# A change to a kernel

A Trainium2 kernel in Tile. Each change is traced through the code before it is run; then its result is given, and at the end why.

## The inputs

From the reference program:

~~~python
D_MODEL = 1024
BATCH = 1
SEQ = 1024
DEPTH = 1
NSA_HEADS = 8
NSA_KV_GROUPS = 2
NSA_HPG = NSA_HEADS // NSA_KV_GROUPS
NSA_HEAD_DIM = 64
N_NSA_BRANCH = 3
CMP_LEN = 32
CMP_STRIDE = 16
CMP_HIDDEN = 128
SLC_LEN = 64
SLC_TOPK = 16
WINDOW = 512
Q_BLOCK = 128
FORCE_SCORE = 1.0e4
GLA_HEADS = 4
GLA_DK = 64
GLA_DV = 128
GLA_GATE_RANK = 16
GLA_GATE_TAU = 16.0
GLA_CHUNK = 64
ROPE_THETA = 500000.0
ROPE_DIM = NSA_HEAD_DIM // 4
D_FF = (8 * D_MODEL + 3 * 256 - 1) // (3 * 256) * 256
EPS = 1e-6
NEG_INF = -1e30
NSA_Q_COLS = NSA_HEADS * NSA_HEAD_DIM
NSA_KV_COLS = N_NSA_BRANCH * 2 * NSA_KV_GROUPS * NSA_HEAD_DIM
NSA_GATE_COLS = NSA_HEADS * N_NSA_BRANCH
GLA_QK_COLS = GLA_HEADS * GLA_DK
GLA_V_COLS = GLA_HEADS * GLA_DV
MERGE_COLS = 2 * D_MODEL
IN_COLS = NSA_Q_COLS + NSA_KV_COLS + NSA_GATE_COLS + 2 * GLA_QK_COLS + 2 * GLA_V_COLS + GLA_GATE_RANK + MERGE_COLS
kernel_name = 'hybrid_nsa_gla_gated_merge_block'
_drawn_inputs = setup_inputs
def setup_inputs(seed: int = 0) -> dict:
    key = jax.random.key(seed)
    ks = jax.random.split(key, 20)
    L = DEPTH
    def nrm(k, shape, scale):
        return jax.random.normal(k, shape, jnp.float32) * scale
    flat_blk = CMP_LEN * NSA_HEAD_DIM
    return {
        'x': nrm(ks[0], (BATCH, SEQ, D_MODEL), 1.0),
        'norm_mix': 1.0 + nrm(ks[1], (L, D_MODEL), 0.02),
        'w_in': nrm(ks[2], (L, D_MODEL, IN_COLS), D_MODEL ** -0.5),
        'cmp_pe_k': nrm(ks[3], (L, CMP_LEN, NSA_HEAD_DIM), 0.1),
        'cmp_pe_v': nrm(ks[4], (L, CMP_LEN, NSA_HEAD_DIM), 0.1),
        'cmp_k_w1': nrm(ks[5], (L, flat_blk, CMP_HIDDEN), flat_blk ** -0.5),
        'cmp_k_w2': nrm(ks[6], (L, CMP_HIDDEN, NSA_HEAD_DIM), CMP_HIDDEN ** -0.5),
        'cmp_v_w1': nrm(ks[7], (L, flat_blk, CMP_HIDDEN), flat_blk ** -0.5),
        'cmp_v_w2': nrm(ks[8], (L, CMP_HIDDEN, NSA_HEAD_DIM), CMP_HIDDEN ** -0.5),
        'gla_gate_w2': nrm(ks[9], (L, GLA_GATE_RANK, GLA_QK_COLS), GLA_GATE_RANK ** -0.5),
        'gla_gate_b': nrm(ks[10], (L, GLA_QK_COLS), 0.1),
        'gla_norm': 1.0 + nrm(ks[11], (L, GLA_DV), 0.02),
        'w_up_nsa': nrm(ks[12], (L, NSA_Q_COLS, D_MODEL), NSA_Q_COLS ** -0.5),
        'w_up_gla': nrm(ks[13], (L, GLA_V_COLS, D_MODEL), GLA_V_COLS ** -0.5),
        'w_out': nrm(ks[14], (L, D_MODEL, D_MODEL), D_MODEL ** -0.5),
        'norm_ffn': 1.0 + nrm(ks[15], (L, D_MODEL), 0.02),
        'w_ffn_gate': nrm(ks[16], (L, D_MODEL, D_FF), D_MODEL ** -0.5),
        'w_ffn_up': nrm(ks[17], (L, D_MODEL, D_FF), D_MODEL ** -0.5),
        'w_ffn_down': nrm(ks[18], (L, D_FF, D_MODEL), D_FF ** -0.5),
        'norm_final': 1.0 + nrm(ks[19], (D_MODEL,), 0.02),
    }
def setup_inputs(seed=0):
    import zlib
    import numpy as np
    out = dict(_drawn_inputs(seed))
    spreads = {}
    factors = {'norm_mix': 3.578,
     'cmp_pe_k': 8.0,
     'cmp_pe_v': 20.92,
     'gla_gate_b': 3.536,
     'gla_norm': 7.603,
     'norm_ffn': 11.771,
     'norm_final': 8.021}
    for name, (base, spread) in spreads.items():
        noise = np.random.default_rng([zlib.crc32(name.encode()), seed]).standard_normal(out[name].shape)
        drawn = base * np.exp(spread * noise) if base else spread * noise
        out[name] = jnp.asarray(drawn.astype(out[name].dtype))
    for name, factor in factors.items():
        out[name] = (out[name] * factor).astype(out[name].dtype)
    return out
~~~

## The kernel

This version passes the check below. Parts that the changes do not touch are left out, as marked.

~~~python
from collections import deque
from contextlib import ExitStack
import numpy as np
import concourse.bass as bass
import concourse.tile as tile
from concourse import mybir
from concourse._compat import with_exitstack
F32 = mybir.dt.float32
F32R = mybir.dt.float32r
BF = mybir.dt.bfloat16
U8 = mybir.dt.uint8
AF = mybir.ActivationFunctionType
OP = mybir.AluOpType
# ... lines 14 to 24 left out
NP, MH = NF // 2, NM // 2
# ... lines 26 to 65 left out
class Fill:
# ... lines 67 to 78 left out
    def cost(self):
        return sum(c for c, _ in self.q)
# ... lines 81 to 90 left out
class Plan:
    def __init__(self, brs, fill, unit):
        self.fill, self.unit = fill, unit
        self.t, self.free = 0.0, dict(A=0.0, D=0.0, P=0.0)
# ... lines 95 to 99 left out
        self.prep = deque()
        self.known = {}
        seen = None
        for b in brs:
            if (b.g, b.i) != seen:
                seen = (b.g, b.i)
                self.prep.append((*seen, len(self.scores)))
            for fn, n in b.scores():
                self.scores.append((b, fn, n))
            b.ready = None
            ts = b.turns()
            for k, (fn, n) in enumerate(ts):
                self.turns.append((b, fn, n, k == len(ts) - 1))
        n = len(self.scores)
        self.prep = deque((g, i, n - k) for g, i, k in self.prep)
# ... lines 115 to 117 left out
    def prepare(self):
        u = self.prep.popleft()[:2]
        self.unit(*u)
        t = self.on("D", self.t, 600.0)
        t = self.on("P", t, 2300.0)
        t = self.on("A", t + COPIED, 600.0)
        self.known[u] = self.on("P", t, 1300.0)
    def score_at(self):
# ... lines 126 to 129 left out
        if self.prep and len(self.scores) <= self.prep[0][2] + PREP:
# ... lines 131 to 135 left out
    def score(self):
# ... lines 137 to 149 left out
        self.s.append((u if b.br else t) + LAT)
# ... lines 151 to 162 left out
    def turn(self):
# ... lines 164 to 169 left out
        self.tb.append(t + LAT)
        self.tb.sort()
        self.pend.append((t + LAT, later, n, b, last))
        if last and b.br:
            self.p += [self.t + LAT] * (1 if b.nkb <= PAIR else 2)
    def value_at(self):
        if not self.pend:
            return None
        t, _, _, b, _ = self.pend[0]
        return max(t, self.o) if b.br == 0 and b.j == 0 else t
    def value(self):
        _, later, n, b, last = self.pend.popleft()
# ... lines 182 to 185 left out
    def run(self):
        ops = dict(T=(self.turn_at, self.turn), S=(self.score_at, self.score), P=(self.value_at, self.value))
# ... lines 188 to 206 left out
def layer_kernel(ctx, tc, a, outT):
    nc = tc.nc
    V, S, P, PE, SP = nc.vector, nc.scalar, nc.gpsimd, nc.tensor, nc.sync
# ... lines 210 to 213 left out
    wpool = tc.alloc_tile_pool(name="wp", bufs=1)
# ... lines 215 to 241 left out
    def big(nm, dt=F32, shape=(1024,)):
        return sb.tile([128, *shape], dt, name=nm, tag="c", bufs=NBIG)
    def prob(nm, dt=F32, shape=(1024,)):
        return sb.tile([128, *shape], dt, name=nm, tag="p", bufs=4)
    def row(nm, dt=F32, shape=(1024,)):
        return rows.tile([128, *shape], dt, name=nm, tag="h", bufs=2 * NK)
    def mid(nm, dt=F32, shape=(512,)):
        return cur["pool"].tile([128, *shape], dt, name=nm, tag=cur["tag"], bufs=cur["bufs"])
    def small(nm, dt=F32, shape=(256,)):
        return sb.tile([128, *shape], dt, name=nm, tag="e", bufs=NSMALL)
    def tiny(nm, n, bufs=2):
        return sb.tile([128, n], F32, name=nm, bufs=bufs)
    def f(ap):
        return ap.bitcast(F32)
# ... lines 256 to 272 left out
    def load_consts():
# ... lines 274 to 279 left out
        P.memset(f(w2b), 0.0)
        for o in (0, 32):
            V.tensor_copy(w2b[o:o + 17, :], t[0:17, :])
        V.tensor_tensor(w2b[64:81, :], t[0:17, :], f(w2b[0:17, :]), OP.subtract)
# ... lines 284 to 290 left out
    def part(src, wh, wl, eng=None, wf=None, dma=SP.dma_start):
        n = src.shape[1]
        wf = (wpool.tile([128, 512], F32, name="wf", bufs=3) if wf is None else wf)[:, :n]
        dma(wf, src)
        S.activation(wh, wf, AF.Copy)
        (eng or V).tensor_tensor(wl, wf, f(wh), OP.subtract)
    def raw_half(src, o, dma=SP.dma_start):
        n = min(4, src.shape[1] - o)
        wf = wpool.tile([128, 512], F32, name="wf", bufs=3)[:, :128 * n]
        dma(wf, src[:, o:o + n, :].rearrange("p a b -> p (a b)"))
        return wf, n
    def half_parts(wf, n):
        wh = wpool.tile([128, 4, 128], F32R, name="wh", bufs=3)
        wl = wpool.tile([128, 4, 128], F32R, name="wl", bufs=3)
        th, tl = [t[:, :n, :].rearrange("p a b -> p (a b)") for t in (wh, wl)]
        S.activation(th, wf, AF.Copy)
        P.tensor_tensor(tl, wf, f(th), OP.subtract)
        return wh, wl
    def half_weights(src, o, dma=SP.dma_start):
        return half_parts(*raw_half(src, o, dma))
    def three(ps, wh, wl, xh, xl, first, last):
        PE.matmul(ps, wh, xh, start=first, stop=False)
        PE.matmul(ps, wh, xl, start=False, stop=False)
        PE.matmul(ps, wl, xh, start=False, stop=last)
    def dense(jobs, two=True, per=1, ready=None):
        w, out = dict(ready or {}), []
        todo = deque((n, o) for n, job in enumerate(jobs) for o in range(0, job[0].shape[1], 4) if (n, o) not in w)
        raw = deque()
        def fetch():
            if todo:
                n, o = todo.popleft()
                raw.append(((n, o), raw_half(jobs[n][0], o)))
# ... lines 323 to 329 left out
        def at(n):
            def getw(k):
                wh, wl = w[n, k // 4 * 4]
                return wh[:, k % 4, :], wl[:, k % 4, :]
            return getw
        out += [(0.0, load if i >= len(w) else lambda: None) for i in range(3)]
        for n in range(len(jobs)):
# ... lines 337 to 342 left out
            out.append((0.0, load))
        return out
    def products(getw, bank, xh, xl, w0, evac, fine=False):
        st, out, n = {}, [], len(xh)
        def at(k, i):
            if k + i == 0:
                st["p"] = bank()
            wh, wl = getw(w0 + k)
            w, x = ((wh, xh[k]), (wh, xl[k]), (wl, xh[k]))[i]
# ... lines 352 to 355 left out
        for k in range(n):
            if fine:
                out += [(216.0, lambda k=k, i=i: at(k, i)) for i in range(3)]
            else:
                out.append((648.0, lambda k=k: [at(k, i) for i in range(3)][2]))
# ... lines 361 to 370 left out
        S.activation(q, q, AF.Exp, scale=-0.5)
        V.tensor_mul(v, v, q)
        V.tensor_mul(v, v, q)
        V.scalar_tensor_tensor(r, v, 1.5, q, op0=OP.add, op1=OP.mult)
    def diagonals(r):
        n, part, out = r.shape[1], r, []
        for i in range(2):
# ... lines 378 to 382 left out
            out.append(dg.rearrange("p a b -> p (a b)"))
# ... lines 384 to 390 left out
    def log_exp():
        tc.keep_in_program_order(S.preload_act_table_set("natural_log_exp_and_others"))
# ... lines 393 to 395 left out
    def log_sigmoid(out, z, before=None):
# ... lines 397 to 399 left out
        S.activation(out, out, AF.Exp, scale=-1.0)
        S.activation(out, out, AF.Ln, bias=1.0)
        V.scalar_tensor_tensor(out, z, 0.0, out, op0=OP.min, op1=OP.subtract)
# ... lines 403 to 417 left out
    def load(dst, src, fn=None):
        tc.keep_in_program_order(fn() if fn else SP.dma_start(dst, src))
    for k in range(NK):
# ... lines 421 to 424 left out
        wh, wl = wh2[:, k % 2, :384], wl2[:, k % 2, :384]
        with tc.high_priority():
# ... lines 427 to 429 left out
            for hf in range(2):
                x, hi = xf[:, hs(hf)], th[:, hs(hf)]
                S.activation(hi, x, AF.Copy, scale=gains[:, 0, k:k + 1])
                if hf == 0 and k:
                    S.activation(wh, wf, AF.Copy)
                elif hf == 0:
                    V.tensor_copy(wh, wf)
                V.scalar_tensor_tensor(tl[:, hs(hf)], x, gains[:, 0, k:k + 1], f(hi), op0=OP.mult, op1=OP.subtract)
                if hf == 0:
                    if k < 2:
                        V.tensor_tensor(wl, wf, f(wh), OP.subtract)
                    else:
                        tc.keep_in_program_order(P.tensor_tensor(wl, wf, f(wh), OP.subtract))
            if 1 < k < NK - 2:
                tc.keep_in_program_order(P.tensor_add(ssq, ssq, sqs))
        w0.append((wh, wl))
# ... lines 446 to 451 left out
        hh.append(th)
        hl.append(tl)
# ... lines 454 to 467 left out
    for k in range(NK):
        wh, wl = w0[k]
        for hf in range(2):
            if k + hf == 0:
                for i, (w, x) in enumerate(((wh, hhf), (wh, hlf), (wl, hhf))):
# ... lines 473 to 475 left out
            for m in range(3):
                three(acc[2 * m + hf], wh[:, bs(m)], wl[:, bs(m)], hhf[hf][k], hlf[hf][k], k == 0, k == NK - 1)
    for n in range(2):
        S.activation(dst[n], acc[n], AF.Copy)
    for hf in range(2):
        tc.keep_in_program_order(S.activation(ssh[:, hs(hf)], ssq[:, hs(hf)], AF.Copy))
        V.tensor_tensor(ssl[:, hs(hf)], ssq[:, hs(hf)], f(ssh[:, hs(hf)]), OP.subtract)
# ... lines 483 to 503 left out
    P.memset(kc, 0.0)
    vc = [[mcst.tile([128, 128], F32R, name=f"vc{g}{o}") for o in range(2)] for g in range(NG)]
    def compress_job(kv):
        d = {}
        def fetch():
            d["w1"] = [big("w1", shape=(8, 128)) for _ in range(2)]
# ... lines 510 to 514 left out
        fetches.append(fetch)
# ... lines 516 to 529 left out
        def hidden():
# ... lines 531 to 537 left out
            P.memset(hd, 0.0)
# ... lines 539 to 543 left out
        def second():
# ... lines 545 to 554 left out
            for g in range(NG):
                src = ps[0:64, 64 * g:64 * (g + 1)]
                for o, v in enumerate(vc[g]):
                    r = slice(64 * o, 64 * o + 64)
                    tc.keep_in_program_order(V.tensor_scalar(v, ident, 0.0, None, op0=OP.mult))
                    S.activation(v[r, 0:64], src, AF.Copy)
                    V.tensor_tensor(v[r, 64:128], src, f(v[r, 0:64]), OP.subtract)
# ... lines 562 to 566 left out
    def key_job(br):
        def evac(p, hf):
# ... lines 569 to 579 left out
            for g in range(NG):
                r, o = slice(64 * g, 64 * g + 64), slice(64 - 64 * g, 128 - 64 * g)
                k = ks[br][g]
                S.activation(k[r, hs(hf)], kt[r, :], AF.Copy)
                V.tensor_tensor(k[o, hs(hf)], kt[r, :], f(k[r, hs(hf)]), OP.subtract)
        return a["w_t"][6 + br], proj(evac)
    def token_weights(src, ncol, per):
        parts, t = [], {}
        def load(k):
# ... lines 589 to 591 left out
            wh, wl = [w[:, o:o + ncol] for w in t["w"]]
            part(src[:, k, :], wh, wl, wf=mid("wt") if ncol > NA else None)
            parts.append((wh, wl))
        return [(0.0, lambda k=k: [load(k), load(k + 1)]) for k in range(0, NK, 2)], parts
    def token_proj(parts, ncol, evac, after={}):
        for b in range(NB):
            ps = ps_t()[:, :ncol]
            for k, (wh, wl) in enumerate(parts):
                PE.matmul(ps, hh[k][:, bs(b)], wh, start=k == 0, stop=False)
                PE.matmul(ps, hh[k][:, bs(b)], wl, start=False, stop=False)
                PE.matmul(ps, hl[k][:, bs(b)], wh, start=False, stop=k == NK - 1)
            evac(ps, b, rtok[:, b:b + 1])
            for fn in after.get(b, []):
# ... lines 605 to 616 left out
    def evac_a(ps, b, rt):
# ... lines 618 to 621 left out
        S.activation(hi, src, AF.Copy, scale=rt)
        V.scalar_tensor_tensor(lo, src, rt, f(hi), op0=OP.mult, op1=OP.subtract)
    vgd = dr.tile([NB, 128, 512], F32, name="vgd")
    def evac_b(ps, b, rt):
        t = mid("vt")
        S.activation(t, ps, AF.Copy, scale=rt)
# ... lines 628 to 631 left out
    lrT = [small("lrT", F32R) for _ in range(4)]
    for t in lrT:
        for o in range(3):
            P.memset(f(t[32 * o:32 * o + 32, :]), float(o != 1))
    def turn_rank(p):
# ... lines 637 to 639 left out
        for o in (0, 64):
            S.activation(lrT[p][o:o + 16, :], ps[0:16, :256], AF.Copy)
        V.tensor_tensor(lrT[p][32:48, :], ps[0:16, :256], f(lrT[p][0:16, :]), OP.subtract)
    def decay(p):
# ... lines 644 to 648 left out
        S.activation(z, ps, AF.Copy)
        log_sigmoid(lsg[p].rearrange("p a b -> p (a b)"), z)
    st = [[mcst.tile([128, 256], F32, name=f"st{i}{j}") for j in range(2)] for i in range(2)]
    for i in range(2):
        for j in range(2):
            P.memset(st[i][j], 0.0)
# ... lines 655 to 658 left out
    for t in QZ:
        P.memset(t, 0.0)
    def gla_prep(c):
# ... lines 662 to 668 left out
        S.activation(cum.rearrange("p a b -> p (a b)"), ps[:, :256], AF.Copy)
# ... lines 670 to 672 left out
        xq = d["xq"] = [prob("xq", shape=(4, 2, 128)) for _ in range(2)]
        qz = QZ[c % 2]
        for o in range(2):
            r = slice(64 * o, 64 * o + 64)
            tc.keep_in_program_order(S.activation(qz[r, o], d["q"][r], AF.Copy))
        def lv(t, h):
            return t.rearrange("p a (n t) -> p a n t", t=2 * h)
        for g, n in ((0, 4), (1, NLV - 4)):
            for i in range(4 * g, 4 * g + n):
                h = LEVELS[i]
                v = lv(cum, h)
                P.tensor_tensor(lv(xx[g][:, i - 4 * g], h), v,
                                v[:, :, :, h - 1:h].to_broadcast([128, 2, 64 // h, 2 * h]), OP.subtract)
            S.activation(xx[g][:, :n], xx[g][:, :n], AF.Abs)
            S.activation(xx[g][:, :n], xx[g][:, :n], AF.Exp, scale=-1.0)
            for i in range(4 * g, 4 * g + n):
# ... lines 689 to 694 left out
                P.tensor_tensor(x[:, :, :, :h], x[:, :, :, :h], lv(d["k"], h)[:, :, :, :h], OP.mult)
# ... lines 696 to 724 left out
    def gla_out(c):
# ... lines 726 to 733 left out
        S.activation(ot.rearrange("p h t -> p (h t)"), po, AF.Copy)
# ... lines 735 to 737 left out
    def gla_turn(c):
# ... lines 739 to 743 left out
        turned["i"] = S.activation(kt.rearrange("p a b -> p (a b)"), ps[:, :256], AF.Copy)
# ... lines 745 to 755 left out
    after = {2: [lambda: turn_rank(0)], 3: [lambda: decay(0)], 4: [lambda: turn_rank(1)],
             5: [lambda: decay(1), lambda: gla_prep(0)]}
    token_proj(wa, NA, evac_a, after)
    gate = gz
    S.activation(gate, gz, AF.Exp, scale=-1.0)
    V.tensor_scalar(gate, gate, 1.0, None, op0=OP.add)
# ... lines 762 to 805 left out
    qr.append([big(f"qr1{h}", shape=(2, 512)) for h in range(2)])
    TZ, gated_in = {}, set()
    def r_job(h):
        def evac(p, hf):
# ... lines 810 to 813 left out
            P.tensor_tensor(t, t, e, OP.mult)
            gated_in.add((h, hf))
        return a["w_t"][12 + h], proj(evac)
    def squares(h, hf):
# ... lines 818 to 822 left out
        S.activation(qh, sq, AF.Copy)
        P.tensor_tensor(ql, sq, f(qh), OP.subtract)
# ... lines 825 to 828 left out
    for n, (h, hf) in enumerate(pieces):
        if n + 1 < len(pieces):
            ahead.append(squares(*pieces[n + 1]))
# ... lines 832 to 839 left out
        S.activation(nq, ps, AF.Ln, scale=-1.0, bias=eps)
        S.activation(nq, nq, AF.Exp, scale=-0.5)
        S.activation(nv, nq, AF.Square, scale=float(np.sqrt(0.5)))
        V.scalar_tensor_tensor(nv, ps, EPS, nv, op0=OP.subtract, op1=OP.mult)
        V.scalar_tensor_tensor(nq, nv, 1.5, nq, op0=OP.add, op1=OP.mult)
        t = tz[:, 0, :]
        V.scalar_tensor_tensor(t, t, ggain, nq, op0=OP.mult, op1=OP.mult)
# ... lines 847 to 851 left out
    for t, o, n in zip(QZ, (CMS, CMW), (512, 320)):
        t = t.rearrange("p a b c -> p (a b c)")[:, :n]
        SP.dma_start(t, a["consts"][:, o:o + n])
        masks.append(t.bitcast(BF))
# ... lines 856 to 865 left out
    rps, order_rp = deque(), deque(i for _, i in units)
    def unit(g, i):
        d = UN[g, i] = {}
        qt = d["q"] = qr[g][i // 4][:, :, bs(i % 4)]
        while len(rps) < 2 and order_rp:
            k = order_rp.popleft()
            rps.append(small("rp", shape=(2, 128)))
# ... lines 873 to 877 left out
        P.tensor_mul(qa, qt, rp[:, 0:1, :].to_broadcast([128, 2, 128]))
        P.tensor_mul(qb, qb, rp[:, 1:2, :].to_broadcast([128, 2, 128]))
        P.tensor_add(qa, qa, qb)
# ... lines 881 to 887 left out
        S.activation(both[:, :, 0], qq, AF.Copy)
        P.tensor_tensor(both[:, :, 1], qq, f(both[:, :, 0]), OP.subtract)
        d["gt"] = gate[:, i, 12 * g:12 * g + 12].rearrange("p (h b) -> p b h", b=3)
    class Branch:
# ... lines 892 to 934 left out
        def weigh(self, pars, ps, z):
# ... lines 936 to 938 left out
            for i, par in reversed(list(enumerate(pars))):
                p, ri, gi = ps[i], r[:, i:i + 1], UN[self.g, self.i]["gt"][:, self.br, h + i:h + i + 1]
                self.p[par] = p
                if par:
                    V.tensor_mul(ri, ri, gi)
                    S.activation(p, p, AF.Copy, scale=ri)
# ... lines 945 to 974 left out
        def turned(self, pt, c):
            th, tl = mid("pth", F32R), mid("ptl", F32R)
            S.activation(th[:, :c], pt[:, :c], AF.Copy)
            V.tensor_tensor(tl[:, :c], pt[:, :c], f(th[:, :c]), OP.subtract)
# ... lines 979 to 1009 left out
        def finish(self):
# ... lines 1011 to 1016 left out
            S.activation(fo[0:64, :], po[64:128, :], AF.Copy)
            if not end:
                t = mid("fp")
                tc.keep_in_program_order(V.tensor_copy(t[0:64, :], po[0:64, :]))
                po = t
            for par in range(2):
                (V if end else P).tensor_tensor(
# ... lines 1024 to 1030 left out
    def up_job(m):
        def make(getw):
            def evac(p, hf):
                t = mid("zt")
                S.activation(t, p, AF.Copy)
# ... lines 1036 to 1044 left out
    def load_ob(hf, hp):
        for h in (2 * hp, 2 * hp + 1):
            if hf == 0:
                obh.append((row if hp else big)("obh", F32R))
                obl.append((row if hp else big)("obl", F32R))
            th, tl, t = obh[h][:, hs(hf)], obl[h][:, hs(hf)], row("obf", shape=(512,)) if hp else mid("obf")
            SP.dma_start(t, ob2[:, h, hs(hf)])
            S.activation(th, t, AF.Copy)
            P.tensor_tensor(tl, t, f(th), OP.subtract)
# ... lines 1054 to 1063 left out
    for g in range(NG):
        for j in range(2):
            th, tl = big("oah", F32R), big("oal", F32R)
            for hf in range(2):
                if g:
                    S.activation(th[:, hs(hf)], oa[g][hf][:, j, :], AF.Copy)
                else:
                    P.tensor_copy(th[:, hs(hf)], oa[g][hf][:, j, :])
                (V if g else P).tensor_tensor(tl[:, hs(hf)], oa[g][hf][:, j, :], f(th[:, hs(hf)]), OP.subtract)
            oah.append(th)
            oal.append(tl)
# ... lines 1075 to 1085 left out
    for _ in range(2):
# ... lines 1087 to 1090 left out
    mg = [[None] * NK for _ in range(2)]
    merged = []
    def let_merged(m):
        if merged:
            za, hf = merged.pop()
            t = mg[hf][m] = row("mg", F32R, (2, 512))
            tc.keep_in_program_order(S.activation(t[:, 0, :], za, AF.Copy))
            V.tensor_tensor(t[:, 1, :], za, f(t[:, 0, :]), OP.subtract)
    def merge_job(m):
        def make(getw):
            out, ps = [], {}
            for hf in range(2):
                def keep_ps(p, hf=hf):
                    ps[hf] = p
                def evac(p, hf=hf):
# ... lines 1106 to 1108 left out
                    tc.keep_in_program_order(S.activation(zz, zz, AF.Sigmoid))
                    let_merged(m - (hf == 0))
                    if m in UP:
                        P.tensor_tensor(zb, u[:, hs(hf)], zb, OP.mult)
# ... lines 1113 to 1116 left out
                    merged.append((za, hf))
# ... lines 1118 to 1129 left out
    fa = tc.alloc_tile_pool(name="fa", bufs=1, reuse_waits="tile")
    cur.update(pool=fa, tag="t", bufs=23)
    x1d = [[dr.tile([128, 512], F32, name="x1d") for _ in range(NM)] for _ in range(2)]
# ... lines 1133 to 1138 left out
    def out_job(hf, m):
        def make(getw):
            def evac(p):
# ... lines 1142 to 1145 left out
                def squares():
                    tc.keep_in_program_order(S.activation(sq, xv, AF.Square))
# ... lines 1148 to 1152 left out
                last.append(squares)
# ... lines 1154 to 1159 left out
    def split(src, th, tl, eng):
        S.activation(th, src, AF.Copy)
        eng.tensor_tensor(tl, src, f(th), OP.subtract)
    def two_parts(t):
        h, l = mid("sqh", F32R), mid("sql", F32R)
        tc.keep_in_program_order(S.activation(h, t, AF.Copy))
        tc.keep_in_program_order(P.tensor_tensor(l, t, f(h), OP.subtract))
# ... lines 1167 to 1174 left out
    los = []
    def flush_los():
        while los:
            tc.keep_in_program_order(los.pop(0)())
    def block(nm, j, t, eng=V, m=None):
        b = XB[nm, j] = (fa if nm in HOME else rows).tile(
            [128, 2, 512], F32R, name="xt", **(HOME[nm] if nm in HOME else dict(tag="h", bufs=2 * NK)))
        th, tl = b[:, 0, :], b[:, 1, :]
        if m is None:
            tc.keep_in_program_order(S.activation(th, t, AF.Copy))
            los.append(lambda: eng.tensor_tensor(tl, t, f(th), OP.subtract))
        else:
            tc.keep_in_program_order(S.activation(th, t, AF.Copy, scale=gain(m)))
            los.append(lambda: V.scalar_tensor_tensor(tl, t, gain(m), f(th), op0=OP.mult, op1=OP.subtract))
# ... lines 1189 to 1191 left out
    def t1_sum(j):
        t = XN[0, j]
        tc.keep_in_program_order(V.tensor_sub(t, XN[1, j], t))
        tc.keep_in_program_order(S.activation(t, t, AF.Copy, scale=gain(j)))
    def scaled_row(j):
        tc.keep_in_program_order(S.activation(XN[1, j], XN[1, j], AF.Copy, scale=gain(j)))
    def t23_sums(j):
        x = XN[1, MH + j]
        for t in (XN[0, j], XN[1, j]):
            tc.keep_in_program_order(V.scalar_tensor_tensor(t, x, gain(MH + j), t, op0=OP.mult, op1=OP.subtract))
    def t4_sum(j):
        t = XN[0, MH + j]
        tc.keep_in_program_order(
            V.scalar_tensor_tensor(t, t, gain(MH + j), XN[0, j], op0=OP.mult, op1=OP.subtract))
# ... lines 1206 to 1213 left out
    minusr = fa.tile([128, 128], F32R, name="minusr", tag="minusr", bufs=1)
# ... lines 1215 to 1219 left out
        S.activation(q, st, AF.Ln, scale=-1.0 / D, bias=eps)
        S.activation(q, q, AF.Exp, scale=-0.5)
        S.activation(v, q, AF.Square, scale=float(np.sqrt(0.5 / D)))
        half_sums[hf] = st, v, q
    def root_end(hf):
        st, v, q = half_sums.pop(hf)
        V.scalar_tensor_tensor(v, st, D * EPS, v, op0=OP.subtract, op1=OP.mult)
        V.scalar_tensor_tensor(rbc[:, hs(hf)], v, 1.5, q, op0=OP.add, op1=OP.mult)
    class Pair:
# ... lines 1229 to 1231 left out
        def loads(self):
            self.raw = {}
            def one(i, o):
                t = self.raw[f"{i + 1}{o + 1}"] = fa.tile([128, 512], F32, name="wr", tag="wr", bufs=NWR)
# ... lines 1236 to 1240 left out
        def sums(self, nm):
            r = self.raw
            if nm not in r:
                x, y = dict(S1=("21", "22"), S2=("S1", "11"), S3=("11", "21"), S4=("12", "S2"))[nm]
                x, y = self.sums(x), self.sums(y)
                t = r[nm] = fa.tile([128, 512], F32, name="ws", tag="ws", bufs=4)
                V.tensor_tensor(t, x, y, OP.add if nm == "S1" else OP.subtract)
            return r[nm]
        def prep(self, step, eng=P):
            t = self.sums(step[0])
            wh = wpool.tile([128, 512], F32R, name="wh", bufs=3)
            wl = wpool.tile([128, 512], F32R, name="wl", bufs=3)
            split(t, wh, wl, eng)
            self.w = dict(self.w, **{step[0]: (wh, wl)})
        def product(self, nm, x, bank, first, after):
            wh, wl = self.w.pop(nm)
            if first:
                self.ps[bank] = ps_m()
            for k in range(MH):
                xh, xl = XB[x, k][:, 0, :], XB[x, k][:, 1, :]
                ps, c = self.ps[bank], slice(128 * k, 128 * k + 128)
                PE.matmul(ps, wh[:, c], xh, start=first and k == 0, stop=False, skip_group_check=not first)
                PE.matmul(ps, wh[:, c], xl, start=False, stop=False, skip_group_check=not first)
                PE.matmul(ps, wl[:, c], xh, start=False, stop=k == MH - 1, skip_group_check=not first)
        def copy(self, nm, bank):
            t = self.s[nm] = mid("sc")
            S.activation(t, self.ps[bank], AF.Copy)
            let_go()
        def after(self, what):
            s, ps = self.s, self.ps
            if what == "21":
                let_go()
            if what.startswith("copy"):
                self.copy(what[4], what[5])
            if what == "11":
                V.tensor_add(s["1"], ps.pop("B"), s["1"])
                self.done(self.p, "11", s.pop("1"), None)
            elif what == "copy3A":
                P.tensor_tensor(s["3"], s["3"], s.pop("5"), OP.add)
                self.done(self.p, "22", s.pop("3"), None)
            elif what == "12":
                V.tensor_add(s["2"], ps.pop("C"), s["2"])
                self.done(self.p, "12", s.pop("2"), None)
            elif what == "21":
                self.done(self.p, "21", None, ps.pop("A"))
    SEVEN = (("11", "11", "A", True, "copy1A"), ("12", "21", "B", True, "11"), ("S2", "T2", "A", False, "copy2A"),
             ("S1", "T1", "C", True, "copy5C"), ("S3", "T3", "A", False, "copy3A"), ("S4", "22", "C", False, "12"),
             ("22", "T4", "A", False, "21"))
    actd = [[dr.tile([128, 512], F32, name="actd") for _ in range(7)] for _ in range(NP)]
    G, US2 = {}, {}
    def columns(blk):
        return rbc[:, hs(int(blk[1]) - 1)]
    def gated(p, blk, t, ps):
        if t is None:
            t = mid("g")
            V.tensor_mul(t, ps, columns(blk))
        else:
            V.tensor_mul(t, t, columns(blk))
        G[p, blk] = t
        held.append((t, columns(blk)))
    held, busy = deque(), [True]
    def let_go():
        while held:
            t, c = held.popleft()
            tc.keep_in_program_order(S.activation(t, t, AF.Silu))
            tc.keep_in_program_order((V if busy else P).tensor_tensor(t, t, c, OP.mult))
    def raised(p, blk, t, ps):
        let_go()
        g = G.pop((p, blk))
        if t is None:
            t = g
        V.tensor_mul(t, g, t if ps is None else ps)
        U = US2.setdefault(p, {})
        U[blk] = t
        d, dma = actd[p], (S if p == NP - 1 else SP).dma_start
        if blk in ("11", "21", "22"):
            dma(d[dict([("11", 0), ("21", 1), ("22", 5)])[blk]], t)
        if "11" in U and "12" in U:
            t1 = U["T1"] = mid("t1")
            V.tensor_sub(t1, U["12"], U.pop("11"))
            dma(d[3], t1)
        if "22" in U and "T1" in U and "T2" not in U:
            t2 = U["T2"] = mid("t2")
            V.tensor_sub(t2, U["22"], U["T1"])
            dma(d[2], t2)
        if "22" in U and "12" in U:
            t3 = U.pop("12")
            P.tensor_tensor(t3, U.pop("22"), t3, OP.subtract)
            dma(d[4], t3)
        if "21" in U and "T2" in U:
            t4 = mid("t4")
            P.tensor_tensor(t4, U.pop("21"), U["T2"], OP.subtract)
            dma(d[6], t4)
            US2.pop(p)
# ... lines 1335 to 1341 stand in the diff
    def first_loads():
        out = []
        for _ in range(EARLY):
            out.append(loads.popleft().loads())
        return [fns[i] for n in (0, 2) for fns in out for i in (n, n + 1)]
    def placed(work, at):
        for i, cost, fn in sorted(at, key=lambda x: -x[0]):
            work.insert(i, (cost, fn))
        return work
    JOB = 11
    def job(m, o, fn, *args, cost=0.0):
        return 3 + JOB * m + o, cost, lambda: fn(*args)
    work = dense([out_job(0, m) for m in range(NM)], False)
    firsts = deque(first_loads())
    at = [job(m, o, load, None, None, firsts.popleft()) for m in range(2, NM) for o in (3, 8)]
    at += [job(m + 1, 8, first_block, m) for m in range(NM - 1)] + [job(m, 2, flush_los) for m in range(2, NM)]
    fill.add(placed(work, at))
    fill.flush()
    work = dense([out_job(1, m) for m in range(NM)], False)
    at = [job(m, o, flush_los) for m in range(NM) for o in (1, 7)]
    at += [job(0, 2, first_block, NM - 1), job(0, 10, sum_parts, 0), job(1, 6, root, 0, cost=450.0), job(2, 5, root_end, 0)]
    for j in range(MH):
        at += [job(1 + j, 2, t1_sum, j), job(1 + j, 8, last_block, "T1", j), job(2 + j, 2, scaled_row, j)]
    for j in range(MH - 1):
        at += [job(MH + 1 + j, 2, t23_sums, j), job(MH + 1 + j, 8, last_block, "T2", j)]
    at += [job(MH + 2 + j, 6, last_block, "T3", j) for j in range(2)]
    fill.add(placed(work, at))
    fill.flush()
    MAKE = [[] for _ in range(26)]
    for i, fn, *n in ((0, t23_sums, 3), (1, last_block, "T2", 3), (2, t4_sum, 0),
                      (3, last_block, "T3", 2), (3, last_block, "T3", 3), (3, t4_sum, 1), (4, last_block, "22", 0), (4, t4_sum, 2), (4, last_block, "22", 1),
                      (5, last_block, "22", 2), (5, last_block, "22", 3), (5, t4_sum, 3),
# ... lines 1374 to 1388 stand in the diff
            order.enter_context(tc.manual_schedule(engines={mybir.EngineType.DVE}))
        if i == OC:
# ... lines 1391 to 1401 stand in the diff
    fb = tc.alloc_tile_pool(name="fb", bufs=1, side="right", reuse_waits="tile")
    x1, wd, split_w = {}, {}, {}
    begun_sums = {}
    def first_sum(c):
        st = begun_sums[0, c.start] = ps_m()[:, :c.stop - c.start]
        PE.matmul(st, minus, sums[0][0][:, c], start=True, stop=False)
    minus = fa.tile([128, 128], F32, name="minus", tag="minus", bufs=1)
    V.tensor_scalar(minus, ones, -1.0, None, op0=OP.mult)
    sums = [[], []]
    H = [slice(0, 320), slice(320, 512)]
    def plus(blk, mp, ps, c=slice(0, 512)):
        xv = x1[blk, mp][:, c]
        V.tensor_add(xv, xv, ps[:, c])
    def square(blk, mp, n, add=True, c=slice(0, 512)):
        sq = mid("sq")
        S.activation(sq[:, c], x1[blk, mp][:, c], AF.Square)
        if add and sums[n]:
            V.tensor_add(sums[n][0], sums[n][0], sq)
        else:
            sums[n].append(sq)
    def store(blk, mp, hf, c=slice(0, 512), late=False):
        m = mp + (MH if blk[0] == "2" else 0)
        xv, at = x1[blk, mp][:, c], slice(512 * hf + c.start, 512 * hf + c.stop)
        ins = V.scalar_tensor_tensor(xv, xv, gains[:, 2, m:m + 1], rbc[:, at], op0=OP.mult, op1=OP.mult)
        if late:
            tc.keep_in_program_order(ins)
        (S if c.start and mp % 2 else SP).dma_start(outT[:, m, at], xv)
    room = fb.tile([128, 512], F32, name="wd", tag="wd21", bufs=NP)
    def load_wd(nm, p):
        if (nm, p) not in wd:
            t = wd[nm, p] = room if (nm, p) == ("21", 0) else fb.tile([128, 512], F32, name="wd", tag="wd" + nm, bufs=NP)
            SP.dma_start(t, a["w_down"][p][int(nm[1]) - 1][int(nm[0]) - 1])
        return wd[nm, p]
    def load_x1(blk, mp):
        t = x1[blk, mp] = mid("x1")
        m, hf = mp + (MH if blk[0] == "2" else 0), int(blk[1]) - 1
        SP.dma_start(t, x1d[hf][m])
    def weight(n, p):
        if n == 0 and p < 3:
            t = fa.tile([128, 512], F32, name="wr", tag="wr", bufs=NWR)
            SP.dma_start(t, a["w_down"][p][0][0])
            return t
        w = {nm: load_wd(nm, p) for nm in (("11",), ("21", "22"))[n]} if n < 2 else {}
        if n in (1, 4):
            w12 = fa.tile([128, 512], F32, name="wr", tag="wr", bufs=NWR)
            SP.dma_start(w12, a["w_down"][p][1][0])
        if n == 1:
            V.tensor_add(w["21"], w["21"], w["22"])
            return w12
        if n == 2:
            s2 = load_wd("11", p)
            V.tensor_sub(s2, wd["21", p], s2)
        if n == 4:
            s3 = wd.pop(("21", p))
            V.tensor_sub(wd["11", p], w12, wd["11", p])
            return s3
        return w["11"] if n == 0 else wd[{2: "11", 3: "21", 5: "11", 6: "22"}[n], p]
    def s3_for(p):
        t = wd["21", p] = fb.tile([128, 512], F32, name="wd", tag="wd21", bufs=NP)
        V.tensor_sub(t, wd["22", p], wd["11", p])
    def both_halves(p, eng):
        wh, wl = split_w[p] = [fb.tile([128, 512], F32R, name="wd", tag="wd" + nm, bufs=NP) for nm in ("21", "11")]
        split(weight(6, p), wh, wl, eng)
    kept = {}
    def operands(n, p, h=None):
        if h == 1:
            return *split_w[p], *[t[:, H[1]] for t in kept[p]]
        ar = fa.tile([128, 512], F32, name="ar", tag="wr", bufs=NWR)
        SP.dma_start(ar, actd[p][n])
        nm, tag, bufs = ("xk", "xT3", MH) if h == 0 and p < ALL + MH else ("xb", "xb", 8)
        x = fa.tile([128, 2, 512], F32R, name=nm, tag=tag, bufs=bufs)
        xh, xl = x[:, 0, :], x[:, 1, :]
        if h is None:
            wh = wpool.tile([128, 512], F32R, name="wh", bufs=3)
            wl = wpool.tile([128, 512], F32R, name="wl", bufs=3)
            split(weight(n, p), wh, wl, P)
        else:
            if p not in split_w:
                both_halves(p, P)
            wh, wl = split_w[p]
            kept[p] = xh, xl
        split(ar, xh, xl, V)
        return (wh, wl, xh, xl) if h is None else (wh, wl, xh[:, H[0]], xl[:, H[0]])
    def second_parts():
        t = sums[1][0]
        h, l = [fa.tile([128, 512], F32R, name="sqh", tag="ws", bufs=4) for _ in range(2)]
        S.activation(h, t, AF.Copy)
        P.tensor_tensor(l, t, f(h), OP.subtract)
        sums[1][:] = [h, l]
    def roots(n, c=slice(0, 512)):
# ... lines 1492 to 1494 left out
        for i, t in list(enumerate(sums[n]))[begun:]:
            PE.matmul(st, minusr if n else minus, t[:, c], start=i == 0, stop=i == len(sums[n]) - 1)
        v, q = [fa.tile([128, 512], F32, name="nv", tag="ws", bufs=4)[:, :w] for _ in range(2)]
        S.activation(q, st, AF.Ln, scale=-1.0 / D, bias=eps)
        S.activation(q, q, AF.Exp, scale=-0.5)
        S.activation(v, q, AF.Square, scale=float(np.sqrt(0.5 / D)))
        V.scalar_tensor_tensor(v, st, D * EPS, v, op0=OP.subtract, op1=OP.mult)
        V.scalar_tensor_tensor(rbc[:, 512 * n + c.start:512 * n + c.stop], v, 1.5, q, op0=OP.add, op1=OP.mult)
    ALL = 4
    BANK = "ABABABA"
    OUT = ("11", "11", "12", "22", "22", "12", "21")
    todo = [(n, p) for n in range(7) for p in range(NP if n < 6 else ALL)]
    todo += [(6, p, h) for h in range(2) for p in range(ALL, NP)]
    ready, ps = deque(), {}
    at = {}
    def when(i, fn, *args):
        at.setdefault(i, []).append(lambda: fn(*args))
# ... lines 1512 to 1519 left out
    def finish_half(i, h):
# ... lines 1521 to 1524 left out
        when(i + 2, sums[0].__delitem__, slice(1, None))
# ... lines 1526 to 1528 left out
    with tc.manual_schedule(engines={mybir.EngineType.SP}):
        for i in range(3):
            ready.append(operands(*todo[i]))
        asked = 3
        q.after(s[4])
        psum("pp4", m=8)
        log_exp()
        for i, (n, p, *h) in enumerate(todo):
            if p == 0:
                if n in (0, 1, 3):
                    ps[BANK[n]] = [ps_m() for _ in range(MH)]
# ... lines 1540 to 1542 left out
            for _ in range(2 if n == 6 and p in (2, 3) and not h else 1):
                if asked < len(todo):
                    ready.append(operands(*todo[asked]))
# ... lines 1546 to 1548 left out
            wh, wl, xh, xl = ready.popleft()
# ... lines 1550 to 1558 left out
            for mp in range(MH):
# ... lines 1560 to 1564 left out
                PE.matmul(dst, wl[:, c], xh, start=False, stop=p == NP - 1, skip_group_check=not first)
# ... lines 1566 to 1577 left out
    fa.release()
    fb.release()
    wpool.release()
# ... lines 1581 to 1625 left out
~~~

## The check

Each version is built for the chip and then run in the instruction-level simulator with its race detector on. The run must end, and the outputs must be finite and agree with the reference within bounds. A version can fail by a data race, a semaphore race, a deadlock, NaN or inf, wrong values, a read of memory that it has not written, or a refusal by the build. The simulator fills memory that was never written with NaN and refuses most reads of bytes that still belong to an earlier tile. Tile gives a tile its slot at its first write; tiles of one tag take their slots in the order in which the code first writes them, while other ready work may be reordered; a deadlock over slots is found when the kernel is built.

## Change 1, to the kernel above

~~~diff
--- before.py
+++ after.py
@@ -1335,7 +1335,7 @@
     pairs = []
     for p in range(NP):
         pairs += [Pair(a["w_gate"], p, gated), Pair(a["w_upf"], p, raised)]
-    EARLY, VA, VB, OC = 3, 3, 18, 20
+    EARLY, VA, VB, OC = 3, 4, 18, 21
     todo = [(q, s) for q in pairs[:EARLY] for s in SEVEN[:2]]
     todo += [(q, s) for q in pairs[:EARLY] for s in SEVEN[2:]] + [(q, s) for q in pairs[EARLY:] for s in SEVEN]
     loads = deque(pairs)
@@ -1374,15 +1374,28 @@
                       (6, last_block, "T4", 0), (6, last_block, "T4", 1), (7, last_block, "T4", 2), (7, last_block, "T4", 3),
                       (0, sum_parts, 1), (2, root, 1), (4, root_end, 1)):
         MAKE[i].append((fn, *n))
+    nth = [0]
+    def weight_parts():
+        nth[0] += 1
+        if nth[0] % 4:
+            return [wpool.tile([128, 512], F32R, name=nm, bufs=3) for nm in ("wh", "wl")]
+        return [fa.tile([128, 512], F32R, name=nm, tag=nm + "4", bufs=1) for nm in ("wh", "wl")]
     def prepare(i):
         if i < len(todo):
             q, s = todo[i]
             if loads and (i in (2 * EARLY + 5, 2 * EARLY + 10) or s is SEVEN[0] and i > 2 * EARLY):
                 loads.popleft().load()
-            q.prep(s, V if VA <= i < VB else P)
+            if not busy:
+                return q.prep(s, P)
+            x = q.sums(s[0])
+            wh, wl = weight_parts()
+            tc.keep_in_program_order(S.activation(wh, x, AF.Copy))
+            los.append(lambda: (V if VA <= i < VB else P).tensor_tensor(wl, x, f(wh), OP.subtract))
+            q.w[s[0]] = wh, wl
     ahead = deque(range(len(todo)))
-    for _ in range(3):
+    for _ in range(4):
         prepare(ahead.popleft())
+        flush_los()
     order = ExitStack()
     for i, (q, s) in enumerate(todo):
         if i == 0:
@@ -1391,11 +1404,13 @@
             order.close()
             busy.clear()
         q.product(*s)
+        if i < len(todo) - 1:
+            q.after(s[4])
+        flush_los()
         if ahead:
             prepare(ahead.popleft())
-        flush_los()
-        if i < len(todo) - 1:
-            q.after(s[4])
+        if busy and i + 5 < len(todo):
+            todo[i + 5][0].sums(todo[i + 5][1][0])
         for fn, *n in MAKE[i] if i < len(MAKE) else ():
             fn(*n)
     rows.release()
~~~

### Trace

1. The diff, in order.
 - The constants `VA` 3→4 and `OC` 20→21 move the engine choice and the end of DVE's manual order.
 - `weight_parts` sends three of four `wh`/`wl` pairs to `wpool` (`bufs=3`), and the fourth to `fa` tags `wh4`/`wl4` (`bufs=1`).
 - While `busy`, `prepare` writes `wh` at once and leaves `wl` in `los`.
 - Four preparations run before the loop instead of three, each followed by `flush_los()`.
 - In the loop, `after` and `flush_los` now precede `prepare`, and `sums` for step i+5 is added on DVE (tags `ws`, `wr`).

2. List sizes. D_FF = 8959//768·256 = 2816, so NF is 22 and `NP` 11. There are 22 pairs and 154 steps. Steps 0–5 are `11`,`12` of pairs 0–2. Steps 6–10, 11–15 and 16–20 are S2,S1,S3,S4,22 of those pairs. Step 21 begins pair 3. `OC = 21` therefore closes the order exactly there.

3. Is each `wl` written before the product that reads it? Steps 0–3 are flushed before the loop. Trip 0 prepares step 4; trip 1 runs `flush_los()` after product 1, and product 4 comes in trip 4. In general, step i+4's `wl` is traced in trip i+1, three trips before its product. Step 24 is prepared in trip 20 and its leftover lambda is flushed in trip 21. The tile dependence orders the read after that write.

4. Does the lambda capture a moving variable? `x`, `wh`, `wl`, `i` are locals of one call of `prepare`, so each entry keeps its own values. For i from 4 to 17 the engine is V, otherwise P. The operands are SBUF tiles, legal on ACT, DVE and GpSimd alike, and the shapes are all [128, 512].

5. Slots while busy. Calls 1,2,3 take the three `wpool` slots and call 4 takes `wh4`. After product 0, step 4 (call 5) needs the slot of step 0. After product 3, step 7 (call 8) needs `wh4` of step 3. Each wait is on a product already traced, so ACT's kept order holds no cycle here.

6. After `busy.clear()` the lookahead is four, while `q.prep` takes only the three `wpool` slots. Trip 21 prepares step 25: the last `wpool` owners are 21, 22, 24, and 21 is done. Trip 22 gives step 26 the slot of 22. Trip 23 prepares step 27, which needs the slot of 24, and product 24 is traced later. Can this close a cycle? Product 24 needs `wh`/`wl` 24, blocks and banks, all from work traced before step 27. It needs nothing from `wh` 27. The write in `split` carries no `keep_in_program_order`, and DVE's manual schedule is now closed. The write waits one product and goes on, so the cost is overlap, not a hang. From there the tag runs one product late to the end; `operands` asks for three after the last product.

7. Do the blocks of `MAKE` still arrive? T2 of block 3 is begun in trip 1, flushed in trip 2 and read at step 6. T3 is begun in trip 3, flushed in 4 and read at 8. Block `22` is begun in trips 4 and 5, flushed by 6 and read at 9. T4 is begun in 6 and 7, flushed by 8 and read at 10. All lows precede their product.

8. Moving `after` before the flush: on DVE, in trip 1 `V.tensor_add(s["1"], ps.pop("B"), s["1"])` waits for product 1 and the copy of trip 0. The lows queued behind it serve step 4 and later, so product 1 does not need them. In trip 9, `columns("12")` needs `rbc` of half 1, written by `root_end` in trip 4. The bank contents are unchanged, and the tile dependences keep evacuation after the matmuls.

9. Early sums and raw weights: is any key missing? Trip 1 asks for step 6, whose pair's loads ran in `firsts`. Pair 3 loads in `prepare(11)`, trip 7; its S2 (step 23) is asked for in trip 18. The last busy trip, 20, asks for step 25, also of pair 3. Raw `22` of pair 0 is last read by the low of step 10, flushed in trip 7 before that load. The same holds for step 15 in trip 12 and step 20 in trip 17.

10. The `ws` tag has four slots and DVE is in program order, so a sum waiting on a later DVE instruction would hang. S1,S2 of pair 0 come in trip 1, S3 in trip 3, S4 in trip 4. S1 of pair 1 comes in trip 6 and needs old S1, whose low (step 7) is flushed in trip 4. S2 needs old S2, read last by S4 in trip 4. S3 in trip 8 needs the read of step 8, flushed in 5; S4 in trip 9 that of step 9, flushed in 6. Pair 2 repeats this five trips on. Pair 3's S1,S2 in trip 18 need steps 17 and 16 (flushed in 14 and 13) and S4 of pair 2 (trip 14). Sums alone close.

11. What else could hold `ws` in trips 2–4? `root` (trip 2) makes `v`, `q` that live until `root_end` (trip 4). If they were `ws`, S1,S2,v,q would fill it, and S3 on DVE in trip 3 would wait for S1, whose low is a later DVE instruction: a deadlock. Their allocation is in lines left out. The later `second_parts` uses `ws` where the earlier `two_parts` uses `mid`, so the earlier `root` need not use `ws`. No printed line shows that fault.

12. The build: `wh4` and `wl4` add 2·2048 = 4096 bytes per partition to `fa`. The total cannot be formed from the printed lines. `q.w[s[0]] = wh, wl` mutates the dictionary in place, where `prep` replaced it. That is right if the constructor, also left out, gives each pair its own; `self.w.pop(nm)` already mutates in place.

13. Weighing: all traced orders close. The riskiest new access is the DVE sum one trip early on `ws`, which step 10 closes for the sums by the flush of the preceding lows. The remaining risks are `root`'s hidden tag (a deadlock) and space in `fa`. The forecast is a pass, with a deadlock the likeliest failure.

Verdict before the run: it passes the check (chance of passing: 66 in 100).

### Result

The version passed the check.

## Why change 1 passed

A near version read memory that it had not written, or went out of bounds:

~~~text
RuntimeError: Attempt to read data for sbuf tensor wl_9971 (id: 1713) accessed memory that's potentially conflicting with
  - wl_9851 (line 304, id: 1694)
~~~

From that version to this one:

~~~diff
--- before.py
+++ after.py
@@ -1336,5 +1336,5 @@
     for p in range(NP):
         pairs += [Pair(a["w_gate"], p, gated), Pair(a["w_upf"], p, raised)]
-    EARLY, VA, VB, OC = 3, 3, 18, 20
+    EARLY, VA, VB, OC = 3, 4, 18, 21
     todo = [(q, s) for q in pairs[:EARLY] for s in SEVEN[:2]]
     todo += [(q, s) for q in pairs[:EARLY] for s in SEVEN[2:]] + [(q, s) for q in pairs[EARLY:] for s in SEVEN]
@@ -1375,4 +1375,10 @@
                       (0, sum_parts, 1), (2, root, 1), (4, root_end, 1)):
         MAKE[i].append((fn, *n))
+    nth = [0]
+    def weight_parts():
+        nth[0] += 1
+        if nth[0] % 4:
+            return [wpool.tile([128, 512], F32R, name=nm, bufs=3) for nm in ("wh", "wl")]
+        return [fa.tile([128, 512], F32R, name=nm, tag=nm + "4", bufs=1) for nm in ("wh", "wl")]
     def prepare(i):
         if i < len(todo):
@@ -1383,11 +1389,12 @@
                 return q.prep(s, P)
             x = q.sums(s[0])
-            wh, wl = [wpool.tile([128, 512], F32R, name=nm, bufs=3) for nm in ("wh", "wl")]
+            wh, wl = weight_parts()
             tc.keep_in_program_order(S.activation(wh, x, AF.Copy))
             los.append(lambda: (V if VA <= i < VB else P).tensor_tensor(wl, x, f(wh), OP.subtract))
             q.w[s[0]] = wh, wl
     ahead = deque(range(len(todo)))
-    for _ in range(3):
+    for _ in range(4):
         prepare(ahead.popleft())
+        flush_los()
     order = ExitStack()
     for i, (q, s) in enumerate(todo):
@@ -1403,6 +1410,6 @@
         if ahead:
             prepare(ahead.popleft())
-        if busy and i + 4 < len(todo):
-            todo[i + 4][0].sums(todo[i + 4][1][0])
+        if busy and i + 5 < len(todo):
+            todo[i + 5][0].sums(todo[i + 5][1][0])
         for fn, *n in MAKE[i] if i < len(MAKE) else ():
             fn(*n)
~~~

The easiest place to break was `wl`. `prepare` now writes `wh` at once but only appends the write of `wl` to `los`, so nothing writes `wl` until a later `flush_los()`. In the loop `q.product(*s)` stands before the flush. Step i+4 is prepared in trip i, flushed in trip i+1 and multiplied in trip i+4, so loop-prepared steps are safe. Steps 0 to 3 are not covered by that. They are covered by the `flush_los()` that follows `prepare(ahead.popleft())` under `for _ in range(4)`.

The near version prepared three steps with no flush there. Its first `q.product(*s)` was therefore traced before any of their `tensor_tensor(wl, ...)`, and read a `wl` that the code had not yet written. Trip 0's flush would have come too late for that one product. The message fits: reading `wl_9971`, likely step 0's tile, met bytes of `wl_9851`, allocated by `half_parts` under the same `wpool` tag `wl`. The rule, that a tile's bytes belong to its predecessor until its first write, comes from the check's description and the message. In the kernel before the change, `split` wrote both parts inside `prep`, which protected the product.

On a chip. No chip run of this version is shown, and a pass in the simulator leaves that open.

The trace in hindsight. The forecast was right. Step 3 decided it: "Steps 0–3 are flushed before the loop" is exactly what the near version lacked, and its recount holds (step 4: prepared in trip 0, flushed in trip 1, multiplied in trip 4). Step 13 nevertheless named the `ws` sums as the riskiest access; the near run broke at `wl`. Steps 5, 6 and 10 recount correctly. The pass settles the doubts left open in steps 11 and 12: no deadlock over `root`'s unprinted tiles, and `fa` had room for the 4096 bytes. Step 11's inference from `second_parts` about those tiles was a guess, and step 12 rested partly on the unprinted constructor.

To carry over. When a change defers a tile's write to a queue that is flushed after the consumer in the loop, check that the items prepared before the loop are flushed before the first trip's read.
